# A change to a kernel

A Trainium2 kernel in raw Bass. Each change is traced through the code before it is run; then its result is given, and at the end why.

## The inputs

From the reference program:

~~~python
D_MODEL = 1024
BATCH = 1
SEQ = 128
DEPTH = 2
DEC_BATCH = 1
DEC_SEQ = 1024
PAST_LEN = 256
GRID_W = 64
D_HY = 512
HY_ORDER = 2
HY_EMB = 33
HY_FFN = 64
HY_FAST_DECAY = 0.3
HY_SLOW_DECAY = 1.5
HY_TARGET = 1e-2
AT_HEADS = 4
AT_DH = 64
AT_DV = 2 * AT_DH
D_AT = AT_HEADS * AT_DV
Q_BLOCK = 128
ROPE_BASE = 10000.0
D_PL = 512
POOL_WINDOWS = (2, 4, 8, 16)
POOL_GC = D_PL // 4
N_BRANCH = 3
NORM_EPS = 1e-6
IN_SPLITS = (3 * D_HY, D_HY, AT_HEADS * 2 * AT_DH, AT_HEADS * 2 * AT_DH, AT_HEADS * AT_DV, D_AT, D_PL, D_PL, N_BRANCH * D_MODEL)
D_IN = 3 * D_HY + D_HY + 2 * AT_HEADS * 2 * AT_DH + AT_HEADS * AT_DV + D_AT + 2 * D_PL + N_BRANCH * D_MODEL
kernel_name = "hybrid_hyena_diffattn_pool_dit_step"
F32 = jnp.float32
_drawn_inputs = setup_inputs
def setup_inputs(seed: int = 0) -> dict:
    key = jax.random.key(seed)
    ks = iter(jax.random.split(key, 40))
    def nrm(shape, s):
        return jax.random.normal(next(ks), shape, F32) * s
    D = D_MODEL
    return {
        'x_prompt': nrm((BATCH, SEQ, D), 1.0),
        'x_sample': nrm((DEC_BATCH, DEC_SEQ, D), 1.0),
        'cache_k': nrm((DEC_BATCH, DEPTH, PAST_LEN, AT_HEADS, 2, AT_DH), 1.0),
        'cache_v': nrm((DEC_BATCH, DEPTH, PAST_LEN, AT_HEADS, AT_DV), 1.0),
        'c': nrm((DEC_BATCH, D), 1.0),
        'c_ctx': nrm((D,), 1.0),
        'norm_g': 1.0 + nrm((DEPTH, D), 0.05),
        'w_ada': nrm((DEPTH, D, 3 * D), 0.5 * D ** -0.5),
        'b_ada': nrm((DEPTH, 3 * D), 0.02),
        'w_in': nrm((DEPTH, D, D_IN), D ** -0.5),
        'hy_conv_w': nrm((DEPTH, 3, 3 * D_HY), 0.5),
        'hy_conv_b': nrm((DEPTH, 3 * D_HY), 0.02),
        'hy_f_w1': nrm((DEPTH, HY_EMB, HY_FFN), HY_EMB ** -0.5),
        'hy_f_b1': nrm((DEPTH, HY_FFN), 0.1),
        'hy_f_w2': nrm((DEPTH, HY_FFN, HY_FFN), HY_FFN ** -0.5),
        'hy_f_b2': nrm((DEPTH, HY_FFN), 0.1),
        'hy_f_w3': nrm((DEPTH, HY_FFN, 2 * HY_ORDER * D_HY), HY_FFN ** -0.5),
        'hy_freq': 1.0 + nrm((DEPTH, 2, HY_FFN), 0.1),
        'hy_bias': nrm((DEPTH, HY_ORDER, D_HY), 0.5),
        'q_norm_g': 1.0 + nrm((DEPTH, AT_DH), 0.05),
        'k_norm_g': 1.0 + nrm((DEPTH, AT_DH), 0.05),
        'lam_q': nrm((DEPTH, 2, AT_DH), 0.1),
        'lam_k': nrm((DEPTH, 2, AT_DH), 0.1),
        'subln_g': 1.0 + nrm((DEPTH, AT_DV), 0.05),
        'pool_w': nrm((DEPTH, 4, POOL_GC, POOL_GC), POOL_GC ** -0.5),
        'pool_scale': 1.0 + nrm((DEPTH, D_PL), 0.1),
        'w_hy_o': nrm((DEPTH, D_HY, D), D_HY ** -0.5),
        'w_at_o': nrm((DEPTH, D_AT, D), D_AT ** -0.5),
        'w_pl_o': nrm((DEPTH, D_PL, D), D_PL ** -0.5),
        'w_out': nrm((DEPTH, D, D), D ** -0.5),
    }
def setup_inputs(seed=0):
    import zlib
    import numpy as np
    out = dict(_drawn_inputs(seed))
    spreads = {}
    factors = {'cache_k': 4.847,
     'cache_v': 4.224,
     'hy_conv_b': 31.905,
     'hy_f_w1': 9.304,
     'hy_f_b1': 24.27,
     'hy_f_w2': 9.015,
     'hy_f_b2': 23.571,
     'hy_f_w3': 10.3,
     'hy_freq': 23.27,
     'q_norm_g': 8.0,
     'lam_q': 8.0,
     'lam_k': 8.0,
     'subln_g': 8.0,
     'pool_scale': 3.858}
    for name, (base, spread) in spreads.items():
        noise = np.random.default_rng([zlib.crc32(name.encode()), seed]).standard_normal(out[name].shape)
        drawn = base * np.exp(spread * noise) if base else spread * noise
        out[name] = __import__('jax').numpy.asarray(drawn.astype(out[name].dtype))
    for name, factor in factors.items():
        out[name] = (out[name] * factor).astype(out[name].dtype)
    return out
~~~

## The kernel

This version passes the check below. Parts that the changes do not touch are left out, as marked.

~~~python
import math
from contextlib import ExitStack, contextmanager
import numpy as np
import concourse.bass as bass
from concourse import mybir
ALU = mybir.AluOpType
ACT = mybir.ActivationFunctionType
AX_X = mybir.AxisListType.X
F32 = mybir.dt.float32
F32R = mybir.dt.float32r
P = 128
D_MODEL = 1024
DEPTH = 2
TS = 1024
TP = 128
# ... lines 16 to 21 left out
DH = 64
# ... lines 23 to 31 left out
KEYS = TS + PAST
QT = TS // P
# ... lines 34 to 65 left out
class Phase:
    def __init__(self, nc, ctx, name):
        self.nc, self.ctx, self.name, self.sems = nc, ctx, name, []
    def sb(self, name, shape, dt=F32):
        return self.ctx.enter_context(self.nc.sbuf_tensor(f"{self.name}_{name}", shape, dt))
# ... lines 71 to 98 left out
def build(nc, A, O):
    with ExitStack() as top:
        def keep(name, shape, dt=F32):
            return top.enter_context(nc.sbuf_tensor(name, shape, dt))
# ... lines 103 to 113 left out
        h_keep = scratch("h_keep", [2, P, KD, NT])
# ... lines 115 to 129 left out
        with nc.Fori(0, DEPTH) as l:
# ... lines 131 to 136 left out
            with ExitStack() as hctx:
                hh = hctx.enter_context(nc.sbuf_tensor("hh", [P, KD, NT], F32R))
                hl = hctx.enter_context(nc.sbuf_tensor("hl", [P, KD, NT], F32R))
                modulated_norm(nc, l, ps, pr, mod, ones, x_state, hh, hl, h_keep)
                mixers_in(nc, A, l, ps, pr, ident, hh, hl, mix, qk)
                values(nc, A, O, l, ps, hh, hl, vrows)
            with nc.Fori(0, 2) as o:
                long_conv(nc, A, l, o, ps, ident, mix, H_dram, Hp_dram, hinv)
            with ExitStack() as hctx:
                hh = hctx.enter_context(nc.sbuf_tensor("hh2", [P, KD, NT], F32R))
                hl = hctx.enter_context(nc.sbuf_tensor("hl2", [P, KD, NT], F32R))
                attention(nc, A, O, l, ps, pr, ident, ones, qk, vrows, mix, hh, hl, h_keep)
                merged = hctx.enter_context(nc.sbuf_tensor("merged", [P, KD, NT], F32))
                branches_out(nc, A, l, ps, hh, hl, mix, merged)
                output(nc, A, O, l, ps, mod, merged, hh, hl, x_state)
def reduce_and_sin(dve, chain, pre, ang, cyc, bias, freq):
    chain(dve.tensor_scalar(ang[:].rearrange("p (c n) -> p c n", c=3), pre, bias, freq, ALU.add, ALU.mult))
    chain(dve.tensor_scalar(cyc[:], ang[:], 1.0 / (2 * math.pi), ROUNDER, ALU.mult, ALU.add))
    chain(dve.tensor_scalar(cyc[:], cyc[:], ROUNDER, None, ALU.subtract))
    for part in (TWO_PI_A, TWO_PI_B, TWO_PI_C):
        chain(dve.scalar_tensor_tensor(out=ang[:], in0=cyc[:], scalar=-part, in1=ang[:], op0=ALU.mult, op1=ALU.add))
    return dve.tensor_scalar(ang[:], ang[:], PI_IN, -PI_IN, ALU.min, ALU.max)
def filter_network(nc, A, l, ps, par, pr, h2h, h2l):
    with phase(nc, "fnet") as ph:
# ... lines 161 to 168 left out
        with nc.Block() as block:
# ... lines 170 to 187 left out
            def _(dve):
# ... lines 189 to 195 left out
                dve.tensor_tensor(h2l[:], h[:, 1, :], h2h[:].bitcast(F32), ALU.subtract).then_inc(s_dve, 1)
# ... lines 197 to 203 left out
def filter_spectrum(nc, A, l, o, ps, pr, mod, ident, h2h, h2l, H_dram, Hp_dram, hinv):
    with phase(nc, "fspec") as ph:
# ... lines 206 to 209 left out
        both = ph.sb("both", [P, 2, 2, NT])
# ... lines 211 to 231 left out
        S = {n: ph.sem(n) for n in names}
# ... lines 233 to 236 left out
        with nc.Block() as block:
# ... lines 238 to 318 left out
            def _(dve):
# ... lines 320 to 322 left out
                def folds(ct):
# ... lines 324 to 333 left out
                    chain.mark(dve.tensor_tensor(buf[:, 1, 1:], s[:, near], s[:, far], ALU.subtract))
                    chain.mark(dve.tensor_tensor(buf[:, 2, 1:], d[:, near], d[:, far], ALU.subtract))
# ... lines 336 to 338 left out
                def low_parts(ct):
                    for f in range(NF):
# ... lines 341 to 344 left out
                        if f < 4:
                            dve.tensor_tensor(xl[:, f, :, cols], bank.rearrange("p (k c) -> p k c", c=P),
                                              xh[:, f, :, cols].bitcast(F32), ALU.subtract).then_inc(S["evl"], 1)
                        else:
                            dve.tensor_copy(mid[:, cols], bank[0:1, 2 * P:3 * P]).then_inc(S["evl"], 1)
                def decayed(ct):
                    for d in range(2):
# ... lines 352 to 355 left out
                        dve.tensor_tensor(taps[:, ct % 2, d, :].rearrange("p (c n) -> p c n", c=3),
                                          ps[:, 3 * d:3 * d + 3, 0:CH],
                                          decay[:, ct, :].rearrange("p (c n) -> p c n", c=3),
                                          ALU.mult).then_inc(S["taps"], 1)
# ... lines 360 to 369 left out
                def matrix_low(t, b):
                    dve.wait_ge(S["dh"], t + 1)
                    dve.wait_ge(S["H"], t + 1)
                    dve.tensor_tensor(dl[:, b], draw[:, b], dh[:, b].bitcast(F32), ALU.subtract).then_inc(S["dl"], 1)
# ... lines 374 to 382 left out
            def _(pool):
                pool.wait_ge(S["w3h"], 1)
                pool.tensor_tensor(w3s[HY_FFN:P], w3[HY_FFN:P], w3s[HY_FFN:P].bitcast(F32), ALU.subtract).then_inc(S["w3l"], 1)
                for ct in range(CT):
# ... lines 387 to 392 left out
                    pool.tensor_tensor(b[:, 0], t[:, 0], t[:, 1], ALU.add).then_inc(S["both"], 1)
                    pool.tensor_tensor(b[:, 1], t[:, 0], t[:, 1], ALU.subtract).then_inc(S["both"], 1)
# ... lines 395 to 459 left out
def modulated_norm(nc, l, ps, pr, mod, ones, x_state, hh, hl, h_keep):
    with phase(nc, "norm") as ph:
# ... lines 462 to 470 left out
        with nc.Block() as block:
            @block.sync
            def _(sp):
                for k in range(KD):
                    sp.dma_start(x[:, k], x_state[l, :, k]).then_inc(s_x[k], 16)
                for k in range(KD):
                    sp.wait_ge(s_hi, 2 * k + 2)
                    sp.dma_start(h_keep[0, :, k], hh[:, k].bitcast(F32)).then_inc(s_out, 16)
                    sp.wait_ge(s_lo, 2 * k + 2)
                    sp.dma_start(h_keep[1, :, k], hl[:, k].bitcast(F32)).then_inc(s_out, 16)
# ... lines 481 to 489 left out
            def _(act):
# ... lines 491 to 499 left out
                for k in range(KD):
                    for n, (st, cols) in enumerate(streams):
                        act.wait_ge(s_hf, 2 * k + n + 1)
                        nc.scalar.activation(hh[:, k, cols], hf[:, k % 2, cols], ACT.Identity,
                                             bias=mod[:, k, st:st + 1]).then_inc(s_hi, 1)
            @block.vector
            def _(dve):
# ... lines 507 to 510 left out
                for st in range(2):
                    chain(dve.scalar_tensor_tensor(out=gain[:, :, st], in0=mod[:, KD:2 * KD, st], scalar=1.0,
                                                   in1=pr("norm_g"), op0=ALU.add, op1=ALU.mult))
                for k in range(KD):
# ... lines 515 to 517 left out
                    for st, cols in streams:
                        dve.scalar_tensor_tensor(out=hf[:, k % 2, cols], in0=x[:, k, cols], scalar=gain[:, k, st:st + 1],
                                                 in1=rstd[:, cols], op0=ALU.mult, op1=ALU.mult).then_inc(s_hf, 1)
                    for n, (st, cols) in enumerate(streams):
                        dve.wait_ge(s_hi, 2 * k + n + 1)
                        dve.scalar_tensor_tensor(out=hl[:, k, cols], in0=hf[:, k % 2, cols], scalar=mod[:, k, st:st + 1],
                                                 in1=hh[:, k, cols].bitcast(F32), op0=ALU.add,
                                                 op1=ALU.subtract).then_inc(s_lo, 1)
# ... lines 526 to 528 left out
def mixers_in(nc, A, l, ps, pr, ident, hh, hl, mix, qk):
    with phase(nc, "mixin") as ph:
# ... lines 531 to 555 left out
        S = {n: ph.sem(n) for n in names}
# ... lines 557 to 562 left out
        with nc.Block() as block:
# ... lines 564 to 608 left out
            def _(pe):
                def proj(t, b):
                    pe.wait_ge(S["lo"], t + 3)
                    pe.wait_ge(S["ev"], t + 1)
                    project(pe, chunks(banks(b)), wh[:, b], wl[:, b], hh, hl, KD).then_inc(S["mm"], 1)
# ... lines 614 to 618 left out
                def proj_part(t, b, half):
# ... lines 620 to 623 left out
                    for k in range(half * KD // 2, (half + 1) * KD // 2):
                        for n, (w, x) in enumerate(((wh, hh), (wh, hl), (wl, hh))):
# ... lines 626 to 632 left out
                with pe.Fori(0, CT) as i:
                    for b in range(2):
# ... lines 635 to 638 left out
                        for n in range(NT // P):
                            last = pe.matmul(ps[:, 6, 2 * n:2 * n + 2], sq[:, n * P:(n + 1) * P], pairs[:, 0:P:DH],
# ... lines 641 to 670 left out
            def _(act):
# ... lines 672 to 701 left out
                with act.Fori(0, CT) as i:
                    for b in range(2):
# ... lines 704 to 711 left out
                        nc.scalar.activation(means[:], ps[:, 6, 0:2 * NT // P], ACT.Sqrt, scale=1.0 / DH,
# ... lines 713 to 715 left out
                        nc.scalar.copy(wide[:].rearrange("p (n c) -> p n c", c=DH),
                                       roots[:].unsqueeze(2).to_broadcast([P, 2 * NT // P, DH])).then_inc(S["wide"], 1)
# ... lines 718 to 733 left out
            def _(pool):
                def low(t, b):
                    pool.wait_ge(S["hi"], t + 1)
                    pool.wait_ge(S["mm"], t + 1)
                    pool.tensor_tensor(wl[:, b], raw[:, b], wh[:, b].bitcast(F32), ALU.subtract).then_inc(S["lo"], 1)
# ... lines 739 to 743 left out
                with pool.Fori(0, 4) as i:
                    for b in range(2):
# ... lines 746 to 748 left out
                        pool.tensor_tensor(by_cos[:], u[:, b, 0:NT], cos[:], ALU.mult).then_inc(S["cos"], 1)
# ... lines 750 to 753 left out
            def _(dve):
# ... lines 755 to 760 left out
                dve.tensor_scalar(gains[:, 0:CT], pr("q_g").to_broadcast([P, CT]), DH ** -0.5, None, ALU.mult
                                  ).then_inc(S["gains"], 1)
                dve.tensor_copy(gains[:, CT:2 * CT], pr("k_g").to_broadcast([P, CT])).then_inc(S["gains"], 1)
# ... lines 764 to 767 left out
                with dve.Fori(0, 6) as i:
                    with chain.loop(i, 6, per=4):
                        for b in range(2):
# ... lines 771 to 775 left out
                            chain(dve.tensor_scalar(dst, u[:, b, 1:1 + n], taps[:, 1:2], taps[:, 3:4],
                                                    ALU.mult, ALU.add))
                            chain(dve.scalar_tensor_tensor(out=dst, in0=u[:, b, 0:n], scalar=taps[:, 0:1], in1=dst,
                                                           op0=ALU.mult, op1=ALU.add))
                            dve.scalar_tensor_tensor(out=dst, in0=u[:, b, 2:2 + n], scalar=taps[:, 2:3], in1=dst,
                                                     op0=ALU.mult, op1=ALU.add).then_inc(S["used"], 1)
                dve.wait_ge(S["in"], 80)
                with dve.Fori(0, CT) as i:
                    with chain.loop(i, CT, per=4):
                        for b in range(2):
# ... lines 786 to 789 left out
                            chain(dve.tensor_tensor(three(turned[:]), banks(b)[:, :, 0:CH], three(sin[:]), ALU.mult))
# ... lines 791 to 795 left out
                            for n, sem in ((0, "sp6"), (4, None), (8, "qr")):
                                dve.wait_ge(S["spread"], 3 * u_ + n // 4 + 2)
                                cols = slice(n * P, min(n + 4, NT // P) * P)
                                ins = dve.tensor_tensor(rot[:, b, cols], turned[:, cols],
                                                        ps[:, 6 + (n // 4) % 2, 0:cols.stop - cols.start], ALU.mult)
# ... lines 801 to 804 left out
                for g in range(4):
# ... lines 806 to 817 left out
                    for cols, off in parts:
                        a = cols.start + off - win // 2
                        chain(dve.tensor_tensor(sq[:, cols], src[:, a:a + cols.stop - cols.start], share[:, b, cols],
                                                ALU.mult))
                    for n_, (cols, off) in enumerate(parts):
                        chain(dve.tensor_tensor(sq[:, cols], sq[:, cols], u[:, b, cols.start + off:cols.stop + off],
                                                ALU.subtract))
                    dve.sem_inc(S["pm"], 1)
                    dve.sem_inc(S["used"], 1)
def values(nc, A, O, l, ps, hh, hl, vrows):
    TT = NT // P
    with phase(nc, "values") as ph:
# ... lines 830 to 836 left out
        with nc.Block() as block:
# ... lines 838 to 858 left out
            def _(dve):
                for k in range(KD):
                    dve.wait_ge(s_hi, k + 1)
                    dve.tensor_tensor(wl[:, k], raw[:, k], wh[:, k].bitcast(F32), ALU.subtract).then_inc(s_lo, 1)
            @block.tensor
            def _(pe):
                for t in range(TT):
# ... lines 866 to 868 left out
                    for k in range(KD):
                        if t == 0:
                            pe.wait_ge(s_lo, k + 1)
                        for n, (x, w) in enumerate(((hh, wh), (hh, wl), (hl, wh))):
# ... lines 873 to 875 left out
def long_conv(nc, A, l, o, ps, ident, mix, H_dram, Hp_dram, hinv):
    with phase(nc, "conv") as ph:
# ... lines 878 to 896 left out
        names = ("vin", "small", "fold", "tr", "evh", "evl", "dve", "hi", "lo", "mm", "zt", "gp", "zh", "zl",
                 "h0", "h1", "d0", "d1", "pfwd", "pz", "pinv", "pev", "evA", "x", "vb", "y", "st")
        S = {n: ph.sem(n) for n in names}
# ... lines 900 to 903 left out
        with nc.Block() as block:
# ... lines 905 to 982 left out
            def _(act):
# ... lines 984 to 993 left out
                def spectrum_high(j, jj):
                    for n in range(2):
                        act.wait_ge(S["gp"], 2 * j + n + 3)
# ... lines 997 to 1020 left out
            def _(pool):
                pool.sem_inc(S["lo"], 2)
                pool.sem_inc(S["gp"], 2)
                def low(t, b):
                    pool.wait_ge(S["hi"], t + 1)
                    pool.tensor_tensor(dl[:, b], draw[:, b], dh[:, b].bitcast(F32), ALU.subtract).then_inc(S["lo"], 1)
                def spectrum(j, jj):
                    pool.wait_ge(S["zt"], j + 3)
                    pool.tensor_tensor(prod[:, jj, 0], prod[:, jj, 0], prod[:, jj, 1], ALU.subtract).then_inc(S["gp"], 1)
                    pool.tensor_tensor(prod[:, jj, 2], prod[:, jj, 2], prod[:, jj, 3], ALU.add).then_inc(S["gp"], 1)
# ... lines 1031 to 1043 left out
                for ct in range(CT):
                    pool.wait_ge(S["vb"], 3 * ct + 3)
                    pool.tensor_tensor(y[:, ct], y[:, ct], v[:, ct], ALU.mult).then_inc(S["y"], 1)
            @block.vector
            def _(dve):
# ... lines 1049 to 1054 left out
                chain(dve.tensor_tensor(fold[:, 1], near, far, ALU.subtract))
                dve.sem_inc(S["fold"], 1)
                for f in range(NF):
                    dve.wait_ge(S["evh"], f + 1)
                    if f < 8:
                        dve.tensor_tensor(xl[:, f // 4, f % 4, :], ps[:, 4 + f % 2, :],
                                          xh[:, f // 4, f % 4, :].bitcast(F32), ALU.subtract).then_inc(S["evl"], 1)
                dve.sem_inc(S["evl"], 1)
                dve.wait_ge(S["pfwd"], 1)
                def products(c, s, h, out, more=()):
                    dve.tensor_tensor(out[0], c, h[0], ALU.mult)
                    dve.tensor_tensor(out[1], s, h[1], ALU.mult)
                    dve.tensor_tensor(out[2], c, h[1], ALU.mult)
                    return dve.tensor_tensor(out[3], s, h[2], ALU.mult)
                pt = [prod[:, 0, n] for n in range(4)]
                chain(products(ps[:, 6, :], ps[:, 7, :], [hp[:, n] for n in range(3)], pt))
                dve.tensor_tensor(zp[:, 0], pt[0], pt[1], ALU.subtract).then_inc(S["pz"], 1)
                dve.tensor_tensor(zp[:, 1], pt[2], pt[3], ALU.add).then_inc(S["pz"], 1)
                dve.wait_ge(S["pz"], 2)
                dve.tensor_scalar(ninv[:], inv[:], -1.0, None, ALU.mult).then_inc(S["dve"], 1)
                chain.n += 1
                with dve.Fori(0, 4) as i:
# ... lines 1077 to 1083 left out
                    for jj in range(2):
                        j = 2 * i + jj
                        for n in range(2):
                            dve.wait_ge(S["zh"], 2 * j + n + 1)
                            at = bass.ds(2 * j + n, 1)
                            dve.tensor_tensor(zl[:, at, :].rearrange("p a n -> p (a n)"), prod[:, jj, 2 * n, :],
                                              zh[:, at, :].rearrange("p a n -> p (a n)").bitcast(F32),
                                              ALU.subtract).then_inc(S["zl"], 1)
# ... lines 1092 to 1095 left out
                for ct in range(CT):
                    dve.wait_ge(S["evA"], ct + 1)
                    bank, even = ps[:, 4 + ct, :], fold[:, 0, ct, :]
                    chain.mark(dve.scalar_tensor_tensor(out=fold[:, 1, ct, :], in0=bank, scalar=inv[:, 2 * ct:2 * ct + 1],
                                                        in1=even, op0=ALU.mult, op1=ALU.add))
                    chain(dve.scalar_tensor_tensor(out=prod[:, 0, ct, :], in0=bank, scalar=ninv[:, 2 * ct:2 * ct + 1],
                                                   in1=even, op0=ALU.mult, op1=ALU.add))
                    for cols, part in ((slice(0, FOLD), fold[:, 1, ct, :]),
                                       (slice(FOLD, TS), prod[:, 0, ct, ::-1]),
                                       (slice(TS, NT), xp[:, ct * P:(ct + 1) * P])):
                        dve.scalar_tensor_tensor(out=v[:, ct, cols], in0=v[:, ct, cols], scalar=bias[:, ct:ct + 1],
                                                 in1=part, op0=ALU.mult, op1=ALU.add).then_inc(S["vb"], 1)
def attention(nc, A, O, l, ps, pr, ident, ones, qk, vrows, mix, hh, hl, h_keep):
    NKEY = KEYS + TP
    CACHE_T = PAST // P
    KT, VT = KEYS // P, NKEY // P
    G = 2
    UNITS = [(u, u * P, 0, KEYS) for u in range(QT)] + [(QT, TS, KEYS, TP)]
    with phase(nc, "attn") as ph:
        qraw = ph.sb("qraw", [P, 2, NT])
        kraw = ph.sb("kraw", [P, 2, NT])
        craw = ph.sb("craw", [P, CACHE_T, 2, 2, DH])
        vraw = kraw[:].rearrange("p c n -> p (c n)")[:, 0:VT * P].rearrange("p (t n) -> p t n", n=P)
        qs = ph.sb("qs", [P, 2, NT], F32R)
        kh = ph.sb("kh", [P, 2, NKEY], F32R)
        kl = ph.sb("kl", [P, 2, NKEY], F32R)
        vh = ph.sb("vh", [P, VT, P], F32R)
        vl = ph.sb("vl", [P, VT, P], F32R)
        prob = ph.sb("prob", [P, 2, 2, KEYS])
# ... lines 1125 to 1127 left out
        nmax = ph.sb("nmax", [P, 2])
        total = ph.sb("total", [P, 2, 2])
        rinv = ph.sb("rinv", [P, 2])
        lam = ph.sb("lam", [P, 4])
        gain = ph.sb("gain", [P, 1])
        nk = ph.sb("nk", [P, P])
        og = ph.sb("og", [P, G * P])
        sq = ph.sb("sq", [P, G * P])
        mean = ph.sb("mean", [P, G])
# ... lines 1137 to 1143 stand in the diff
        fills = {u: [(a, min(4, n // P - a)) for a in range(0, n // P, 4)] for u, _, _, n in UNITS}
        F_OF, f_all = {}, 0
        for u, *_ in UNITS:
            F_OF[u] = f_all
            f_all += len(fills[u])
        NU, NPV, NX = len(UNITS), QT // G + 1, 2 * len(UNITS)
        NLOAD = 16 * (8 + 2 * CACHE_T)
        LAST = {G * g + G - 1: g for g in range(NPV - 1)} | {QT: NPV - 1}
        flat = ps[:].rearrange("p b n -> p (b n)")
# ... lines 1153 to 1165 left out
        with nc.Block() as block:
            @block.sync
            def _(sp):
                def load(h):
                    for t, dst in enumerate((qraw, kraw)):
                        for c in range(2):
                            for d in range(2):
                                sp.dma_start(dst[d * DH:(d + 1) * DH, c], qk[t, h][c * DH:(c + 1) * DH, :]
                                             ).then_inc(S["q"], 16)
                    hc = bass.ds(h * P, P)
                    for t in range(CACHE_T):
                        src = A["cache_k"][l, t * P:(t + 1) * P, hc].rearrange("p (c n) -> p c n", c=2)
                        for d in range(2):
                            sp.dma_start(craw[:, t, :, d], src).then_inc(S["q"], 16)
                def load_values(h):
                    hc = bass.ds(h * P, P)
                    sp.dma_start(vraw[:, 0:QT], vrows[0:QT, :, hc].rearrange("t p c -> p t c")).then_inc(S["v"], 16)
                    sp.dma_start(vraw[:, QT:KT], A["cache_v"][l, :, hc].rearrange("(t p) c -> p t c", p=P)
                                 ).then_inc(S["v"], 16)
# ... lines 1185 to 1190 stand in the diff
                    load_values(h)
                    sp.wait_ge(S["nk"], h + 1)
                    sp.dma_start(O["new_k"][l, :, bass.ds(h * P, P)], nk[:]).then_inc(S["nkst"], 16)
                    if not last:
                        sp.wait_ge(S["vl"], h + 1)
                        load(h + 1)
                    for g in range(NPV):
                        sp.wait_ge(S["y"], NPV * h + g + 2)
# ... lines 1199 to 1203 left out
                sp.wait_ge(S["nkst"], 16 * HEADS)
                sp.wait_ge(S["hin"], 32)
            @block.tensor
            def _(pe):
                pe.wait_ge(S["lam"], 1)
                pe.matmul(ps[:, 6, 0:2], ones[0:DH, :], lam[0:DH, 0:2], start=True, stop=True).then_inc(S["lps"], 1)
                def turn_keys(h):
# ... lines 1211 to 1215 left out
                    for c in range(2):
                        last = pe.transpose(new_turned[:, c * DH:(c + 1) * DH], kraw[0:DH, c, TS:NT], ident[0:DH, 0:DH])
                    last.then_inc(S["ctr"], 1)
                def scores(h, u, c):
                    _, q0, k0, n = UNITS[u]
                    pe.wait_ge(S["exp"], NX * h + 2 * u + c + 1)
                    for m, keys in enumerate((kh, kl)):
                        for at in range(0, n, 512):
                            width = min(512, n - at)
                            last = pe.matmul(flat[:, 1536 * c + at:1536 * c + at + width], qs[:, c, q0:q0 + P],
                                             keys[:, c, k0 + at:k0 + at + width], start=(m == 0), stop=(m == 1))
                    last.then_inc(S["s"], 1)
                def first_scores(h, c):
                    if c == 0:
                        pe.wait_ge(S["ql"], h + 1)
                        pe.wait_ge(S["kl"], h + 1)
# ... lines 1232 to 1237 stand in the diff
                    pe.wait_ge(S["w"], NU * h + u + 1)
                    at, cnt = fills[u][f]
                    pe.wait_ge(S["wl"], f_all * h + F_OF[u] + f + 1)
                    for q in range(cnt):
                        last = pe.transpose(ps[:, 6, q * P:(q + 1) * P], w[:, (at + q) * P:(at + q + 1) * P],
                                            ident[:])
                    last.then_inc(S["tr"], 1)
                def with_v(h, g, u, half=None):
                    v0, kt = (KT, 1) if g == NPV - 1 else (0, KT)
                    if half in (None, 0):
                        pe.wait_ge(S["wl"], f_all * h + F_OF[u] + len(fills[u]) + 1)
                        if g == 0:
                            pe.wait_ge(S["vl"], h + 1)
                        pe.wait_ge(S["y"], NPV * h + g + 1)
                    width = group(g)[1]
                    for k in {None: range(kt), 0: range(kt // 2), 1: range(kt // 2, kt)}[half]:
                        for m, (a, b) in enumerate(((vh, wh), (vh, wl), (vl, wh))):
# ... lines 1255 to 1260 left out
                    for j in range(group(g)[1] // P):
                        last = pe.matmul(area(G)[:, j:j + 1], sq[:, j * P:(j + 1) * P], ones[:, 0:1], start=True,
                                         stop=True)
                    last.then_inc(S["sum"], 1)
                def spread(h, g):
                    pe.wait_ge(S["rt"], NPV * h + g + 1)
                    for j in range(group(g)[1] // P):
                        last = pe.matmul(area(G * P)[:, j * P:(j + 1) * P], root[:, j:j + 1].to_broadcast([P, P]),
# ... lines 1269 to 1275 stand in the diff
                            first_scores(h + 1, 0)
                        if u - 4 in LAST:
                            spread(h, LAST[u - 4])
                        if u >= 1:
                            turn(h, u - 1, 0)
                        if u - 3 in LAST:
                            with_v(h, LAST[u - 3], u - 3, 1)
                        if u + 1 < NU:
                            scores(h, u + 1, 1)
                        if u == NU - 2 and not last:
                            turn_keys(h + 1)
                        if u >= 1 and len(fills[u - 1]) > 1:
                            turn(h, u - 1, 1)
                        if u - 3 in LAST:
                            sums(h, LAST[u - 3])
                        if u - 2 in LAST and u < NU - 1:
                            with_v(h, LAST[u - 2], u - 2, 0)
                        if u >= 1 and len(fills[u - 1]) > 2:
                            turn(h, u - 1, 2)
                        if u - 2 in LAST and u >= NU - 1:
                            with_v(h, LAST[u - 2], u - 2, 0)
# ... lines 1297 to 1303 stand in the diff
                    spread(h, NPV - 1)
                pe.wait_ge(S["lexp"], 1)
# ... lines 1306 to 1317 stand in the diff
                    act.wait_ge(S["q"], NLOAD * (h + 1))
                    if not (isinstance(h, int) and h == 0):
                        act.wait_ge(S["s"], NX * h)
                    nc.scalar.copy(kh[:, :, 0:TS], kraw[:, :, 0:TS]).then_inc(S["kh"], 1)
                    nc.scalar.copy(kh[:, :, KEYS:NKEY], kraw[:, :, TS:NT]).then_inc(S["kh"], 1)
                    act.wait_ge(S["ctr"], h + 1)
                    nc.scalar.copy(kh[:, :, TS:KEYS], keys_turned).then_inc(S["kc"], 1)
                    act.wait_ge(S["nkst"], 16 * h)
                    nc.scalar.copy(nk[:], new_turned).then_inc(S["nk"], 1)
                def softmax(h, u, c):
                    n = UNITS[u][3]
                    act.wait_ge(S["max"], NX * h + 2 * u + c + 1)
                    if u != 1:
                        act.wait_ge(S["w"], NU * h + max(0, u - 1))
                    nc.scalar.activation(prob[:, u % 2, c, 0:n], flat[:, 1536 * c:1536 * c + n], ACT.Exp,
                                         bias=nmax[:, c:c + 1], accum_out=total[:, u % 2, c:c + 1]
                                         ).then_inc(S["exp"], 1)
# ... lines 1335 to 1337 left out
                    if f == 0 and u % G == 0 and u != G:
                        act.wait_ge(S["pv"], NPV * h + max(0, u // G - 1) + 1)
                    nc.scalar.copy(weights(wh, u, at, cnt),
                                   ps[:, 6, 0:cnt * P].rearrange("p (k c) -> p k c", c=P)
                                   ).then_inc(S["wh"], 1)
                def take(h, g):
                    act.wait_ge(S["pv"], NPV * h + g + 2)
                    act.wait_ge(S["y"], NPV * h + g + 1)
                    width = group(g)[1]
# ... lines 1347 to 1353 stand in the diff
                            softmax(h, u + 1, 0)
                        if u - 3 in LAST:
                            take(h, LAST[u - 3])
                        if u >= 1 and len(fills[u - 1]) > 1:
                            high(h, u - 1, 1)
                        if u + 1 < NU:
                            softmax(h, u + 1, 1)
                        if u == NU - 2 and not last:
                            split_keys(h + 1)
                        if u >= 1 and len(fills[u - 1]) > 2:
                            high(h, u - 1, 2)
                        if u == 2:
                            act.wait_ge(S["v"], 48 * h + 48)
                            act.wait_ge(S["pv"], NPV * h + 1)
                            nc.scalar.copy(vh[:], vraw).then_inc(S["vh"], 1)
                    if not last:
# ... lines 1370 to 1379 stand in the diff
                def rest_of_keys(h):
                    pool.wait_ge(S["kh"], 2 * h + 2)
                    pool.tensor_tensor(kl[:, :, 0:TS], kraw[:, :, 0:TS], kh[:, :, 0:TS].bitcast(F32),
                                       ALU.subtract).then_inc(S["kl1"], 1)
                def inverse_root(h, g):
                    pool.wait_ge(S["mean"], NPV * h + g + 1)
                    if g:
                        pool.wait_ge(S["bc"], NPV * h + g)
# ... lines 1388 to 1400 stand in the diff
                        if u - 3 in LAST:
# ... lines 1402 to 1410 stand in the diff
                chain = Chain(dve, S["dve"])
                dve.sem_inc(S["wl"], 1)
                dve.sem_inc(S["pv"], 1)
                dve.sem_inc(S["y"], 1)
                dve.sem_inc(S["st"], 16)
                chain(dve.memset(power[:], -0.5))
                dve.tensor_tensor(lam[0:DH, 0:2], pr("lam_q", DH), pr("lam_k", DH), ALU.mult).then_inc(S["lam"], 1)
                dve.wait_ge(S["lexp"], 1)
                chain(dve.tensor_tensor(lam[:, 3:4], lam[:, 3:4], lam[:, 2:3], ALU.subtract))
                chain(dve.tensor_tensor(lam[:, 3:4], lam[:, 3:4], pr("lam_init"), ALU.subtract))
                chain(dve.tensor_tensor(gain[:], pr("subln_g"), pr("one_less"), ALU.mult))
                def round_queries(h):
                    dve.wait_ge(S["q"], NLOAD * (h + 1))
                    dve.wait_ge(S["s"], NX * h)
# ... lines 1425 to 1431 stand in the diff
                                      ALU.subtract).then_inc(S["kl"], 1)
# ... lines 1433 to 1438 stand in the diff
                    dve.tensor_reduce(nmax[:, c:c + 1], flat[:, 1536 * c:1536 * c + n], AX_X, ALU.max,
                                      negate=True).then_inc(S["max"], 1)
                def scales(h, u):
                    dve.wait_ge(S["exp"], NX * h + 2 * u + 4)
                    if u:
                        dve.wait_ge(S["w"], NU * h + u)
                    chain(dve.reciprocal(rinv[:], total[:, u % 2]))
                    chain(dve.tensor_tensor(rinv[:, 1:2], rinv[:, 1:2], lam[:, 3:4], ALU.mult))
                    dve.sem_inc(S["rp"], 1)
                def low(h, u, f):
                    dve.wait_ge(S["wh"], f_all * h + F_OF[u] + f + 1)
                    at, cnt = fills[u][f]
                    dve.tensor_tensor(weights(wl, u, at, cnt),
                                      ps[:, 6, 0:cnt * P].rearrange("p (k c) -> p k c", c=P),
                                      weights(wh, u, at, cnt).bitcast(F32), ALU.subtract
                                      ).then_inc(S["wl"], 1)
                def combine(h, u):
                    n = UNITS[u][3]
                    dve.wait_ge(S["gp"], NU * h + u + 1)
                    if u:
                        dve.wait_ge(S["tr"], f_all * h + F_OF[u])
                    dve.scalar_tensor_tensor(out=w[:, 0:n], in0=prob[:, u % 2, 0, 0:n], scalar=rinv[:, 0:1],
                                             in1=prob[:, u % 2, 1, 0:n], op0=ALU.mult, op1=ALU.add).then_inc(S["w"], 1)
                def means(h, g):
                    dve.wait_ge(S["sum"], NPV * h + g + 1)
                    n = group(g)[1] // P
                    dve.tensor_scalar(mean[:, 0:n], area(n), 1.0 / DV, EPS, ALU.mult, ALU.add
                                      ).then_inc(S["mean"], 1)
                def scale(h, g):
                    dve.wait_ge(S["bc"], NPV * h + g + 1)
                    dve.wait_ge(S["st"], 16 * (NPV * h + g + 1))
                    width = group(g)[1]
# ... lines 1471 to 1477 stand in the diff
                            maximum(h, u + 1, 0)
                        elif u == NU and not last:
                            maximum(h + 1, 0, 0)
                        if u >= 1:
                            low(h, u - 1, 0)
                        if u == NU - 1 and not last:
                            round_queries(h + 1)
                        if u - 4 in LAST:
                            scale(h, LAST[u - 4])
                        if u + 1 < NU:
                            maximum(h, u + 1, 1)
                        if u >= 1 and len(fills[u - 1]) > 1:
                            low(h, u - 1, 1)
                        if u - 3 in LAST:
                            means(h, LAST[u - 3])
                        if u < NU:
                            combine(h, u)
                        if u >= 1 and len(fills[u - 1]) > 2:
                            low(h, u - 1, 2)
                        if u == NU - 1 and not last:
# ... lines 1498 to 1511 stand in the diff
                body(HEADS - 1, True)
def branches_out(nc, A, l, ps, hh, hl, mix, merged):
    KO = KD + CT
    NW = CT + KD
    with phase(nc, "branch") as ph:
        raw = ph.sb("raw", [P, 2, KO, P])
        wh = ph.sb("wh", [P, 2, KO, P], F32R)
        wl = ph.sb("wl", [P, 2, KO, P], F32R)
# ... lines 1520 to 1524 left out
        S = {n: ph.sem(n) for n in names}
# ... lines 1526 to 1530 left out
        with nc.Block() as block:
# ... lines 1532 to 1553 left out
            def _(pe):
                pe.sem_inc(S["z"], 2)
                with pe.Fori(0, N_BRANCH) as br:
                    for t in range(CT):
# ... lines 1558 to 1563 left out
                        project(pe, chunks(banks(b)), wh[:, b], wl[:, b], hh, hl, KD).then_inc(S["z"], 1)
                    with pe.Fori(0, KD // 2) as i:
                        for b in range(2):
# ... lines 1567 to 1571 left out
                            project(pe, chunks(banks(0)), wh[:, b], wl[:, b], hh, hl, KD).then_inc(S["g"], 1)
# ... lines 1573 to 1610 left out
            def _(pool):
                pool.sem_inc(S["lo"], 2)
                def low(br, t, b, size):
                    pool.wait_ge(S["hi"], NW * br + t + 1)
                    pool.tensor_tensor(wl[:, b, 0:size], raw[:, b, 0:size], wh[:, b, 0:size].bitcast(F32),
                                       ALU.subtract).then_inc(S["lo"], 1)
# ... lines 1617 to 1623 left out
            def _(dve):
# ... lines 1625 to 1629 left out
                with dve.Fori(0, N_BRANCH) as br:
                    for t in range(CT):
# ... lines 1632 to 1634 left out
                        dve.tensor_tensor(gate[:, b], gate[:, b], yin[:], ALU.mult).then_inc(S["gated"], 1)
                        dve.wait_ge(S["yh"], CT * br + t + 1)
                        dve.tensor_tensor(yl[:, t], gate[:, b], yh[:, t].bitcast(F32), ALU.subtract
                                          ).then_inc(S["yl"], 1)
                    with dve.Fori(0, KD // 2) as i:
                        for b in range(2):
# ... lines 1641 to 1643 left out
                            dve.tensor_tensor(three(gate[:, b]), banks(1)[:, :, 0:CH], three(gate[:, b]),
                                              ALU.mult).then_inc(S["p"], 1)
# ... lines 1646 to 1648 left out
def output(nc, A, O, l, ps, mod, merged, mh, ml, x_state):
    with phase(nc, "out") as ph:
# ... lines 1651 to 1656 left out
        S = {n: ph.sem(n) for n in names}
        s_w, s_x, s_st = (S["w0"], S["w1"]), (S["x0"], S["x1"]), (S["st0"], S["st1"])
        with nc.Block() as block:
# ... lines 1660 to 1696 left out
            def _(pool):
                pool.sem_inc(S["lo"], 2)
                with pool.Fori(0, KD // 2) as i:
                    for b in range(2):
                        pool.wait_ge(S["hi"], 2 * i + b + 1)
                        pool.tensor_tensor(wl[:, b], raw[:, b], wh[:, b].bitcast(F32), ALU.subtract).then_inc(S["lo"], 1)
# ... lines 1703 to 1717 left out
            def _(dve):
# ... lines 1719 to 1721 left out
                for k in range(KD):
                    dve.wait_ge(S["mh"], k + 1)
                    dve.tensor_tensor(ml[:, k], merged[:, k], mh[:, k].bitcast(F32), ALU.subtract).then_inc(S["ml"], 1)
                with dve.Fori(0, KD // 2) as i:
                    for b in range(2):
# ... lines 1727 to 1736 left out
                        for k, (part, st) in enumerate(((slice(0, cut), 1), (slice(cut, CH), 0))):
                            dve.scalar_tensor_tensor(out=three[:, 2, part], in0=bank[:, 2, part],
                                                     scalar=g[:, st:st + 1], in1=three[:, 2, part], op0=ALU.mult,
                                                     op1=ALU.add)
                        dve.scalar_tensor_tensor(out=three[:, 0:2], in0=bank[:, 0:2, 0:CH], scalar=g[:, 1:2],
                                                 in1=three[:, 0:2], op0=ALU.mult, op1=ALU.add).then_inc(S["xo"], 1)
def _transform(length, kind, k, at):
    k, at = np.asarray(k, np.float64), np.asarray(at, np.float64)
# ... lines 1745 to 1752 left out
def constants():
# ... lines 1754 to 1777 left out
    kc, ks = np.arange(TP), np.arange(TP)
    ks[0] = TP
    half = lambda q: (np.where((q == 0) | (q == TP), 0.5, 1.0) / TP)[:, None]
    C["dft_prompt"] = np.stack([_transform(TP, "c", kc, t + 0.5), _transform(TP, "s", ks, t + 0.5),
                                half(kc) * _transform(TP, "c", kc, t + 0.5).T,
                                half(ks) * _transform(TP, "s", ks, t + 0.5).T], axis=1)
    C["dft_prompt_taps"] = np.stack([_transform(TP, "c", kc, t), _transform(TP, "s", kc, t),
# ... lines 1785 to 1797 left out
    half_dim = DH // 2
# ... lines 1799 to 1801 left out
    ang = ang[(np.arange(P) % DH) // 2]
# ... lines 1803 to 1808 left out
    C["pairs"] = np.kron(np.eye(2), np.ones((DH, DH)))
# ... lines 1810 to 1865 left out
def kernel(**inputs):
# ... lines 1867 to 1876 left out
    return (y[TS:][None], y[:TS][None], r["out_new_k"].reshape(1, DEPTH, TP, HEADS, 2, DH),
            r["out_new_v"].reshape(1, DEPTH, TP, HEADS, DV))
~~~

## The check

Each version is built for the chip and then run in the instruction-level simulator with its race detector on. The run must end, and the outputs must be finite and agree with the reference within bounds. A version can fail by a data race, a semaphore race, a deadlock, NaN or inf, wrong values, a read of memory that it has not written, or a refusal by the build. The simulator fills memory that was never written with NaN and refuses most reads of bytes that still belong to an earlier tile.

## Change 1, to the kernel above

~~~diff
--- before.py
+++ after.py
@@ -1137,7 +1137,7 @@
         root = ph.sb("root", [P, G])
         power = ph.sb("power", [P, 1])
         y = ph.sb("y", [P, G * P])
-        names = ("lam", "lps", "lexp", "q", "v", "ctr", "kh", "kc", "kl", "kl1", "qh", "ql", "cl", "vh", "vl", "nk", "nkst",
+        names = ("lam", "lps", "lexp", "q", "v", "ctr", "kh", "kc", "kl", "kl1", "qh", "ql", "ql1", "cl", "vh", "vl", "nk", "nkst",
                  "hin", "s", "max", "exp", "rp", "gp", "w", "tr", "wh", "wl", "pv", "o", "sum", "mean", "rt", "bc", "y",
                  "st", "dve", "pow")
         S = {n: ph.sem(n) for n in names}
@@ -1185,6 +1185,7 @@
                     sp.dma_start(vraw[:, KT], vrows[QT, :, hc]).then_inc(S["v"], 16)
                 def body(h, last):
                     sp.wait_ge(S["ql"], h + 1)
+                    sp.wait_ge(S["ql1"], h + 1)
                     sp.wait_ge(S["kl"], h + 1)
                     sp.wait_ge(S["kl1"], h + 1)
                     sp.wait_ge(S["cl"], h + 1)
@@ -1232,6 +1233,7 @@
                         pe.wait_ge(S["kl1"], h + 1)
                         pe.wait_ge(S["cl"], h + 1)
                     else:
+                        pe.wait_ge(S["ql1"], h + 1)
                         pe.wait_ge(S["nk"], h + 1)
                     scores(h, 0, c)
                 def turn(h, u, f):
@@ -1269,7 +1271,7 @@
                                          ident[:], start=True, stop=True)
                     last.then_inc(S["bc"], 1)
                 def body(h, last):
-                    for u in range(NU + 1):
+                    for u in range(1, NU + 1):
                         if u + 1 < NU:
                             scores(h, u + 1, 0)
                         elif u == NU and not last:
@@ -1297,7 +1299,11 @@
                     if not last:
                         first_scores(h + 1, 1)
                     with_v(h, NPV - 2, NU - 2, 1)
+                    if not last:
+                        scores(h + 1, 1, 0)
                     sums(h, NPV - 2)
+                    if not last:
+                        scores(h + 1, 1, 1)
                     spread(h, NPV - 2)
                     with_v(h, NPV - 1, NU - 1)
                     sums(h, NPV - 1)
@@ -1306,12 +1312,12 @@
                 turn_keys(0)
                 first_scores(0, 0)
                 first_scores(0, 1)
+                for c in range(2):
+                    scores(0, 1, c)
                 heads(pe, body)
             @block.scalar
             def _(act):
                 act.sem_inc(S["exp"], 2)
-                act.dma_start(hh[:].bitcast(F32), h_keep[0]).then_inc(S["hin"], 16)
-                act.dma_start(hl[:].bitcast(F32), h_keep[1]).then_inc(S["hin"], 16)
                 act.wait_ge(S["lps"], 1)
                 nc.scalar.activation(lam[:, 2:4], ps[:, 6, 0:2], ACT.Exp).then_inc(S["lexp"], 1)
                 def split_keys(h):
@@ -1347,7 +1353,7 @@
                     nc.scalar.copy(og[:, 0:width], area(width))
                     nc.scalar.activation(sq[:, 0:width], area(width), ACT.Square).then_inc(S["o"], 1)
                 def body(h, last):
-                    for u in range(NU + 1):
+                    for u in range(1, NU + 1):
                         if u >= 1:
                             high(h, u - 1, 0)
                         if u + 1 < NU:
@@ -1370,10 +1376,17 @@
                         for c in range(2):
                             softmax(h + 1, 0, c)
                     take(h, NPV - 2)
+                    if not last:
+                        for c in range(2):
+                            softmax(h + 1, 1, c)
                     take(h, NPV - 1)
                 split_keys(0)
-                for c in range(2):
-                    softmax(0, 0, c)
+                act.wait_ge(S["v"], 48)
+                act.dma_start(hh[:].bitcast(F32), h_keep[0]).then_inc(S["hin"], 16)
+                act.dma_start(hl[:].bitcast(F32), h_keep[1]).then_inc(S["hin"], 16)
+                for u in range(2):
+                    for c in range(2):
+                        softmax(0, u, c)
                 heads(act, body)
             @block.gpsimd
             def _(pool):
@@ -1388,13 +1401,15 @@
                     n = group(g)[1] // P
                     pool.tensor_tensor(root[:, 0:n], mean[:, 0:n], power[:].to_broadcast([P, n]),
                                        ALU.pow).then_inc(S["rt"], 1)
+                def second_map(h, u):
+                    n = UNITS[u][3]
+                    pool.wait_ge(S["rp"], NU * h + u + 1)
+                    pool.tensor_tensor(prob[:, u % 2, 1, 0:n], prob[:, u % 2, 1, 0:n],
+                                       rinv[:, 1:2].to_broadcast([P, n]), ALU.mult).then_inc(S["gp"], 1)
                 def body(h, last):
-                    for u in range(NU + 1):
+                    for u in range(1, NU + 1):
                         if u < NU:
-                            n = UNITS[u][3]
-                            pool.wait_ge(S["rp"], NU * h + u + 1)
-                            pool.tensor_tensor(prob[:, u % 2, 1, 0:n], prob[:, u % 2, 1, 0:n],
-                                               rinv[:, 1:2].to_broadcast([P, n]), ALU.mult).then_inc(S["gp"], 1)
+                            second_map(h, u)
                         if u == 2:
                             pool.wait_ge(S["vh"], h + 1)
                             pool.tensor_tensor(vl[:], vraw, vh[:].bitcast(F32), ALU.subtract).then_inc(S["vl"], 1)
@@ -1402,9 +1417,12 @@
                             inverse_root(h, LAST[u - 3])
                         if u == NU - 2 and not last:
                             rest_of_keys(h + 1)
+                    if not last:
+                        second_map(h + 1, 0)
                     inverse_root(h, NPV - 2)
                     inverse_root(h, NPV - 1)
                 rest_of_keys(0)
+                second_map(0, 0)
                 heads(pool, body)
             @block.vector
             def _(dve):
@@ -1425,7 +1443,7 @@
                     dve.tensor_copy(qs[:], qraw[:]).then_inc(S["qh"], 1)
                 def split_queries(h):
                     dve.wait_ge(S["qh"], h + 1)
-                    dve.tensor_tensor(qs[DH:P], qraw[DH:P], qs[DH:P].bitcast(F32), ALU.subtract
+                    dve.tensor_tensor(qs[DH:P, 0], qraw[DH:P, 0], qs[DH:P, 0].bitcast(F32), ALU.subtract
                                       ).then_inc(S["ql"], 1)
                     dve.wait_ge(S["kh"], 2 * h + 2)
                     dve.tensor_tensor(kl[:, :, KEYS:NKEY], kraw[:, :, TS:NT], kh[:, :, KEYS:NKEY].bitcast(F32),
@@ -1433,6 +1451,8 @@
                     dve.wait_ge(S["kc"], h + 1)
                     dve.tensor_tensor(kl[:, :, TS:KEYS], keys_turned, kh[:, :, TS:KEYS].bitcast(F32),
                                       ALU.subtract).then_inc(S["cl"], 1)
+                    dve.tensor_tensor(qs[DH:P, 1], qraw[DH:P, 1], qs[DH:P, 1].bitcast(F32), ALU.subtract
+                                      ).then_inc(S["ql1"], 1)
                 def maximum(h, u, c):
                     dve.wait_ge(S["s"], NX * h + 2 * u + c + 1)
                     n = UNITS[u][3]
@@ -1471,7 +1491,7 @@
                     dve.scalar_tensor_tensor(out=y[:, 0:width], in0=og[:, 0:width], scalar=gain[:],
                                              in1=area(width), op0=ALU.mult, op1=ALU.mult).then_inc(S["y"], 1)
                 def body(h, last):
-                    for u in range(NU + 1):
+                    for u in range(1, NU + 1):
                         if u < NU:
                             scales(h, u)
                         if u + 1 < NU:
@@ -1498,14 +1518,24 @@
                             split_queries(h + 1)
                     if not last:
                         maximum(h + 1, 0, 1)
+                        scales(h + 1, 0)
+                        maximum(h + 1, 1, 0)
                     means(h, NPV - 2)
+                    if not last:
+                        maximum(h + 1, 1, 1)
                     scale(h, NPV - 2)
+                    if not last:
+                        combine(h + 1, 0)
                     means(h, NPV - 1)
                     scale(h, NPV - 1)
                 round_queries(0)
                 split_queries(0)
                 for c in range(2):
                     maximum(0, 0, c)
+                scales(0, 0)
+                for c in range(2):
+                    maximum(0, 1, c)
+                combine(0, 0)
                 with dve.Fori(0, HEADS - 1) as h:
                     with chain.loop(h, HEADS - 1, per=2 * NU):
                         body(h, False)
~~~

### Trace

1. Hunks in order.
- Names: adds semaphore "ql1".
- Sync body: adds a wait on "ql1" before `load_values(h)`.
- PE `first_scores`, c=1 branch: adds a wait on "ql1".
- PE, act, pool and dve bodies: `range(NU + 1)` becomes `range(1, NU + 1)`.
- PE tail: `scores(h+1,1,0)` and `scores(h+1,1,1)` are put around `sums(h, NPV-2)`; the prologue gets `scores(0,1,c)`. PSUM columns 0–1279 and 1536–2815 (banks 0–2 and 3–5).
- Act: the hh/hl loads move after `split_keys(0)` and a wait on "v" ≥ 48; unit 1's softmaxes move to the tail and the prologue.
- Pool: `second_map` becomes a function; unit 0's call moves. It touches prob[:, 0, 1], rinv and "gp".
- Dve: the query low part is cut in two (c=0 gives "ql", c=1 gives "ql1"); unit 0's scales and combine and unit 1's maxima move.

2. Constants: QT=8, so NU=9, NX=18, NPV=5, LAST={1:0, 3:1, 5:2, 7:3, 8:4}. Is the old u=0 trip fully replaced? At u=0, u-2, u-3 and u-4 are negative and not in LAST, and every `u >= 1` branch is off. PE did scores(h,1,0) and scores(h,1,1); act did softmax(h,1,0) and (h,1,1); pool did its multiply for unit 0; dve did scales(h,0), maximum(h,1,0), maximum(h,1,1), combine(h,0). Each now appears once in the prologue for head 0 and once under `if not last` for h+1. The last head adds none. Nothing is lost or doubled.

3. Chain count. `chain.loop(h, HEADS - 1, per=2 * NU)` expects 18. Scales chains two instructions. Body trips u=1..8 give 16, and scales(h+1,0) in the tail gives 2, so 18. The prologue's scales(0,0) adds 2 before the loop is entered. The Chain class is left out, but the stated per-trip count still matches the code.

4. The split query. `qs[DH:P, 0]` gives "ql" and `qs[DH:P, 1]` gives "ql1"; both operands start at partition 64, and shapes are [64, NT]. The copy of all of qs is ordered by the "qh" wait. PE c=0 reads only `qs[:, c, ...]` with c=0, so dve's late write of plane 1 shares no bytes with it. The first plane-1 matmul is first_scores(h,1), after `pe.wait_ge(S["ql1"], h + 1)`. Later units follow on PE. Can qraw be overwritten too early? `load(h + 1)` comes after sync's wait on "ql1" in the same body. The next round_queries waits "s" ≥ 18(h+1), met only when all of head h's scores are done, because scores(h+1,·) are issued after them on PE. Closed.

5. Prologue. Act: split_keys(0), then wait "v" ≥ 48. Does "v" depend on act's later work? Sync waits ql, ql1, kl, kl1 and cl at 1. These need "kh" and "kc", given by split_keys(0), plus pool's rest_of_keys(0) and dve's split_queries(0). None needs a softmax. load_values(0) then issues three DMAs, 48 in all. Full completion of all three is what the wait names, which is the form the Trainium skill's DMA page asks for, since smaller counts say nothing of which bytes have landed. hh and hl have no printed reader inside attention, and sync still waits "hin" ≥ 32 at the end.

6. Prologue values. "exp" starts at 2. softmax(0,0,0) gives 3, which scores(0,1,0) waits for (2·1+0+1). softmax(0,0,1) gives 4, which scores(0,1,1) and scales(0,0) both need. scales gives "rp"=1; pool, after rest_of_keys(0), runs second_map(0,0) and gives "gp"=1. Dve does maximum(0,1,0) ("s" ≥ 3) and (0,1,1) ("s" ≥ 4), then combine(0,0) with "gp" ≥ 1. Act's softmax(0,1,c) needs "max" ≥ 3 and 4. No cycle.

7. The tail of a middle head, as queues.
- PE, u=9: first_scores(h+1,0), spread(h,2), turn(h,8,0), with_v(h,3,7,0). After the loop: first_scores(h+1,1), with_v half 1, scores(h+1,1,0), sums(h,3), scores(h+1,1,1), spread(h,3), with_v(h,4), sums(h,4), spread(h,4).
- Act: high(h,8,0), softmax(h+1,0,0/1), take(h,3), softmax(h+1,1,0/1), take(h,4).
- Dve: maximum(h+1,0,0), low(h,8,0), scale(h,2), maximum(h+1,0,1), scales(h+1,0), maximum(h+1,1,0), means(h,3), maximum(h+1,1,1), scale(h,3), combine(h+1,0), means(h,4), scale(h,4).
- Pool: second_map(h+1,0), inverse_root(h,3), inverse_root(h,4).

8. Is there a cycle? PE reaches scores(h+1,1,0) and waits "exp" ≥ 18(h+1)+3: softmax(h+1,0,0), which needs only maximum(h+1,0,0) and "w" ≥ 9(h+1), from combine(h,8) at u=8. Dve's scales needs both unit-0 softmaxes; the second needs maximum(h+1,0,1), just before it. maximum(h+1,1,0) gets its scores. sums(h,3) needs take(h,3): with_v half 1 was issued earlier, and "y" ≥ 5h+4 is scale(h,2). means(h,3) follows. scores(h+1,1,1) needs softmax(h+1,0,1), already past. Pool's second_map has "rp", then inverse_root gets "mean". spread, scale(h,3) and then combine(h+1,0) follow. with_v(h,4) gets "y" ≥ 5h+5. take(h,4) sits behind softmax(h+1,1,1), whose maximum precedes scale(h,3). The order runs to its end.

9. Buffer reuse, since moved code meets new neighbours. Is rinv overwritten by scales(h+1,0) while unit 8 still reads it? scales has no "w" wait at u=0, but its "exp" wait needs softmax(h+1,0,·), which waited "w" ≥ 9(h+1); combine(h,8) had itself waited for pool's "gp". Closed.

10. Is w overwritten by combine(h+1,0) while PE transposes unit 8? With u=0 there is no "tr" wait. Earlier on dve, though, low(h,8,0) waited "wh", which act's high(h,8,0) gives only after its copy of those transposes. That high's wait on "tr" is in left-out lines; the printed low still precedes the moved combine just as it preceded the old one.

11. prob[:, 1] and total[:, 1]: softmax(h+1,1) skips the "w" wait, but act has already passed "w" ≥ 9(h+1), which covers combine(h,7) and scales(h,7). nmax[:, c]: maximum(h+1,1,c) waits for scores that themselves waited for the prior exp on that c. The score banks are freed by that same exp, and the prior maximum precedes it.

12. Unit-8 weights: high(h+1,0,0) in the next trip waits "pv" ≥ 5(h+1)+1, all of head h's products. take(h,4) overwrites og and sq after "y" ≥ 5h+5. keys_turned and new_turned: their placement is left out; the new scores come after first_scores, which waited "cl" and "nk". Where `area` lies is also left out; in steady trips scores(h,u+1,1) likewise falls between with_v half 1 and sums, and scores(h,u+1,0) falls while earlier groups are open, so the new placing asks nothing different of those banks.

13. Next head, u=1: scales(h,1) waits "exp" ≥ 18h+6 and "w" ≥ 9h+1, both supplied by the previous tail. scores(h,2,0) waits 18h+5. Last head: tail calls are skipped and totals match. One more semaphore is a small growth; the total in use is not printed.

14. Weighing: no fault is found. The riskiest new access is combine(h+1,0) writing w without a "tr" wait, closed by `dve.wait_ge(S["wh"], ...)` in low(h,8,0), with the rinv reuse next, closed by the softmax wait on "w". The residual risk lies in the left-out layout of `area`. The forecast is that the version passes.

Verdict before the run: it passes the check (chance of passing: 90 in 100).

### Result

The version passed the check.

## Why change 1 passed

A near version failed with a data race:

~~~text
RaceCondition: Serialization hazard (Pool instruction with Q7 core 4 reading SBUF partitions 64-79 then Pool instruction with Q7 core 0 reading SBUF partitions 64-79): the earlier instruction is Pool instruction #169 and engine Pool is only synchronized with Pool instructions through #168 when the current instruction issues; two Q7 cores both reading, or both writing, the same 16 SBUF partitions at the same time can corrupt data and hang the Pool engine (seen on trn2 hardware). Make the Pool engine wait for the earlier instruction's completion before it issues the current one.
Earlier instruction:
[cut]
~~~

From that version to this one:

~~~diff
--- before.py
+++ after.py
@@ -1402,8 +1402,4 @@
                     pool.tensor_tensor(root[:, 0:n], mean[:, 0:n], power[:].to_broadcast([P, n]),
                                        ALU.pow).then_inc(S["rt"], 1)
-                def rest_of_queries(h):
-                    pool.wait_ge(S["qh"], h + 1)
-                    pool.tensor_tensor(qs[DH:P, 1], qraw[DH:P, 1], qs[DH:P, 1].bitcast(F32), ALU.subtract
-                                       ).then_inc(S["ql1"], 1)
                 def second_map(h, u):
                     n = UNITS[u][3]
@@ -1422,6 +1418,4 @@
                         if u == NU - 2 and not last:
                             rest_of_keys(h + 1)
-                        if u == NU - 1 and not last:
-                            rest_of_queries(h + 1)
                     if not last:
                         second_map(h + 1, 0)
@@ -1429,5 +1423,4 @@
                     inverse_root(h, NPV - 1)
                 rest_of_keys(0)
-                rest_of_queries(0)
                 second_map(0, 0)
                 heads(pool, body)
@@ -1459,4 +1452,6 @@
                     dve.tensor_tensor(kl[:, :, TS:KEYS], keys_turned, kh[:, :, TS:KEYS].bitcast(F32),
                                       ALU.subtract).then_inc(S["cl"], 1)
+                    dve.tensor_tensor(qs[DH:P, 1], qraw[DH:P, 1], qs[DH:P, 1].bitcast(F32), ALU.subtract
+                                      ).then_inc(S["ql1"], 1)
                 def maximum(h, u, c):
                     dve.wait_ge(S["s"], NX * h + 2 * u + c + 1)
~~~

The likeliest place to break was the split query. The near version put the second half on Pool, in `rest_of_queries`, with operands `qs[DH:P, 1]` and `qraw[DH:P, 1]` starting at partition 64. Pool counts its Q7 cores from an operand's start partition, so core 0 reads partitions 64-79. A Pool instruction starting at partition 0 has core 4 on those partitions.

The message names exactly that pair: core 4, then core 0. The earlier one is likely `rest_of_keys(0)`, followed by `rest_of_queries(0)`, which waits only for "qh", a DVE increment. The cut message does not name the instructions, and the loop pair at `u == NU - 1` has the same shape. The rule, from the message, is that Pool must wait for the earlier instruction's completion. The GPSIMD page likewise says that consecutive Pool instructions are no barrier between cores.

Here the subtract is a `dve.tensor_tensor`, given "ql1" after "cl", so it involves no Q7 core. The printed Pool compute instructions left in attention all start at partition 0, including the moved `second_map`, so each core keeps its own partitions. On DVE both SBUF inputs start at 64, one quadrant, so it is not the first instruction of a pair in the Vector page's hang clause. "ql1" still gates `first_scores` for c=1 and the value loads.

On a chip. No chip run of this version is shown, and a pass in the simulator leaves that open.

The trace in hindsight. The forecast was right. Steps 7 and 8 decided it, ordering the four queues through a head's tail. Recounted: 16 + 2 = 18 chained instructions, three DMAs for 48, "exp" 18(h+1)+3, "y" 5h+4 and 5h+5 all agree with the code. The gap is that step 4 saw that "both operands start at partition 64" but did not say why the engine matters, and no step looked at Q7 cores for the moved `second_map`, so the nearest failure was not among the risks closed. Steps 10 and 12 lean on left-out lines (the "tr" wait, `area`); the pass settles both for the simulator only.

To carry over. When work on a partition slice such as `DH:P` is split off or moved to Pool, recount which Q7 core serves which partitions against the neighbouring Pool instructions, and look for a wait on the earlier one's completion. On DVE, check instead that the two SBUF inputs start in one quadrant.
